# A change to a kernel

A Trainium2 kernel in raw Bass. Each change is traced through the code before it is run; then its result is given, and at the end why.

## The inputs

From the reference program:

~~~python
D_MODEL = 1024
BATCH = 1
SEQ = 512
DEPTH = 1
CHUNK = 64
BAND_PREV = 8
BAND = (BAND_PREV + 1) * CHUNK
REL_CLIP = 256
N_REL = REL_CLIP + CHUNK
W_A = D_MODEL // 2
HEAD_A = 64
H_A = W_A // HEAD_A
W_B = D_MODEL // 2
HEAD_B = 64
H_B = W_B // HEAD_B
DECAY_LORA = 64
A_LORA = 64
GATE_LORA = 128
D_FF = 4 * D_MODEL
ATT_COLS = 3 * W_A
RWKV_COLS = 3 * W_B + DECAY_LORA + A_LORA + GATE_LORA
GATE_COLS = 2 * D_MODEL
IN_COLS = ATT_COLS + RWKV_COLS + GATE_COLS
RMS_EPS = 1e-6
GN_EPS = HEAD_B * 1e-5
NEG_INF = -1e30
DEPTH_2 = 2
N_EVEN = (DEPTH_2 + 1) // 2
N_ODD = DEPTH_2 // 2
MIX_WIDTH = D_MODEL
HALF = MIX_WIDTH // 2
ML_HEADS = 4
ML_HD = HALF // ML_HEADS
ML_CHUNK = 64
FOX_HEADS = 8
FOX_HD = HALF // FOX_HEADS
FOX_QBLOCK = 128
SSM_HEADDIM = 64
SSM_HEADS = HALF // SSM_HEADDIM
SSM_GROUPS = 2
SSM_HPG = SSM_HEADS // SSM_GROUPS
SSM_STATE = 128
SSM_CONV = 4
SSM_CHUNK = 128
SSM_CONV_CH = HALF + 2 * SSM_GROUPS * SSM_STATE
POOL_WINDOWS = (2, 4, 8, 16)
FFN_CONV = 3
def setup_inputs(seed=0):
    out = dict(first_inputs(seed))
    for name, value in second_inputs(seed + 1).items():
        if name != "x":
            out[name + "_2"] = value
    return out
def setup_inputs(seed=0):
    import zlib
    import numpy as np
    out = dict(_drawn_inputs(seed))
    spreads = {}
    factors = {'ev_ml_norm_2': 8.0,
     'od_conv_b_2': 8.0,
     'od_d_skip_2': 8.0,
     'od_ssm_norm_2': 8.0,
     'od_pool_b_2': 8.0,
     'od_pool_scale_2': 2.824,
     'ffn_conv_b_2': 6.562}
    for name, (base, spread) in spreads.items():
        noise = np.random.default_rng([zlib.crc32(name.encode()), seed]).standard_normal(out[name].shape)
        drawn = base * np.exp(spread * noise) if base else spread * noise
        out[name] = __import__('jax').numpy.asarray(drawn.astype(out[name].dtype))
    for name, factor in factors.items():
        out[name] = (out[name] * factor).astype(out[name].dtype)
    return out
~~~

## The kernel

This version passes the check below. Parts that the changes do not touch are left out, as marked.

~~~python
from contextlib import ExitStack
import numpy as np
import concourse.bass as bass
from concourse import mybir
F32 = mybir.dt.float32
F32R = mybir.dt.float32r
BF16 = mybir.dt.bfloat16
I32 = mybir.dt.int32
ALU = mybir.AluOpType
ACT = mybir.ActivationFunctionType
AX_X = mybir.AxisListType.X
P = 128
T = 512
NT = T // P
D = 1024
KD = D // P
# ... lines 17 to 19 left out
HD = 64
ML_HEADS = 4
# ... lines 22 to 27 left out
RMS_EPS = 1e-6
LN_EPS = 1e-5
GN_EPS = HD * 1e-5
# ... lines 31 to 34 left out
EARLY_GATES = tuple((m, j) for m in range(3, 8) for j in range(2))
BAND_BESIDE = (("gate", 0),) + tuple(("turn", i) for i in range(4)) + tuple(
    ("gate", n) for n in range(1, len(EARLY_GATES)))
EVEN_FIRST = (("tile", 24), ("tile", 25), ("tile", 26), ("tile", 27), ("tile", 16), ("tile", 17), ("tile", 18),
              ("tile", 19), ("turn", 0), ("turn", 1), ("tile", 20), ("turn", 2), ("turn", 3), ("tile", 21),
              ("tile", 22), ("tile", 23))
EVEN_BESIDE = (("tile", 8), ("tile", 9), ("tile", 10), ("tile", 11), ("tile", 0), ("turn", 0), ("tile", 1),
               ("turn", 1), ("tile", 2), ("turn", 2), ("tile", 3), ("turn", 3), ("tile", 4), ("tile", 5),
               ("tile", 6), ("tile", 7), ("tile", 12), ("tile", 13), ("tile", 14), ("tile", 15)
# ... lines 44 to 49 stand in the diff
WORK = 50
VECTORS = [("pre_mix_g", 8), ("gate_bias", 16), ("shift_mu", 14), ("w0", 4), ("a0", 4), ("k_k", 4),
           ("k_a", 4), ("r_k", 4), ("ln_x_w", 4), ("ln_x_b", 4), ("post_mix_g", 8), ("pre_ffn_g", 8),
           ("post_ffn_g", 8), ("ev_b", 28), ("ev_bi", 1), ("ev_bf", 1), ("ev_bff", 1), ("ml_norm", 4),
           ("conv_w", 32), ("conv_b", 8), ("dt_bias", 1), ("a_log", 1), ("d_skip", 4), ("ssm_norm", 4),
# ... lines 55 to 57 left out
CONSTANTS = [("ident", 128), ("same_head", 128), ("levels", HD * (LEVELS - 2)),
             ("level0_t", HD), ("ident64", HD), ("mask4", 512), ("diag_qk", 128), ("diag_st", 128), ("inv_count", 64), ("eps", 3)]
def merge_order():
    order = [("gate", 0)]
# ... lines 62 to 66 left out
    at, out = 0, {}
# ... lines 68 to 71 left out
class Signal:
    def __init__(self, sem):
        self.sem, self.base = sem, 0
    def at(self, n):
        return self.base + n
    def close(self, n):
        self.base += n
class Chain:
    def __init__(self, sem):
        self.sem, self.n = sem, 0
# ... lines 82 to 85 left out
    def link(self, eng, ins):
        eng.wait_ge(self.sem, self.mark(ins))
class Weights:
    def __init__(self, raw, split, landed, high_done, low_done, unit_used, source, n_units):
        self.raw, self.split, self.landed, self.source, self.n_units = raw, split, landed, source, n_units
        self.high_done, self.low_done, self.unit_used = high_done, low_done, unit_used
        self.block, self.loaded, self.highs, self.lows, self.used = 0, 0, 0, 0, 0
        self.release = []
    def take(self, pe):
        unit, i = divmod(self.block, UNIT)
        if i == 0:
            pe.wait_ge(self.low_done, unit + 1)
        self.block += 1
        return [self.split[:, unit % SPLIT, half, i * P:(i + 1) * P] for half in range(2)]
    def free(self, ins, signal=None, n=0):
        if self.block % UNIT == 0:
            if signal is None:
                self.used += 1
                ins.then_inc(self.unit_used, 1)
                self.release.append((self.unit_used, self.used))
            else:
                self.release.append((signal.sem, signal.at(n)))
    def ahead(self):
        return min(self.n_units, len(self.release) + SPLIT - 1)
    def load(self, sp, upto=None):
        while self.loaded < (min(self.n_units, self.ahead() + RING) if upto is None else upto):
            u = self.loaded
            if u >= RING:
                sp.wait_ge(self.low_done, u - RING + 1)
            sp.dma_start(self.raw[:, u % RING, :], self.source[u]).then_inc(self.landed[u % RING], 16)
            self.loaded += 1
    def round_high(self, act, scalar, upto=None):
        while self.highs < (self.ahead() if upto is None else min(self.ahead(), upto)):
            u = self.highs
            act.wait_ge(self.landed[u % RING], 16 * (u // RING + 1))
            if u >= SPLIT:
                act.wait_ge(*self.release[u - SPLIT])
            scalar.activation(self.split[:, u % SPLIT, 0, :], self.raw[:, u % RING, :],
                              ACT.Copy).then_inc(self.high_done, 1)
            self.highs += 1
    def subtract_low(self, pool, gpsimd, upto=None):
        while self.lows < (self.ahead() if upto is None else min(self.ahead(), upto)):
            u = self.lows
            pool.wait_ge(self.high_done, u + 1)
            gpsimd.tensor_tensor(self.split[:, u % SPLIT, 1, :], self.raw[:, u % RING, :],
                                 self.split[:, u % SPLIT, 0, :].bitcast(F32), ALU.subtract
# ... lines 132 to 140 stand in the diff
        for signal, n in self.counts:
            signal.close(n)
def network(nc, x_t, vectors, constants, rel_rev, stream, bias_line, bias_rows, gate_rows, out_t):
    n_units = stream.shape[0]
    ctx = ExitStack()
    with ctx:
# ... lines 147 to 153 left out
        xs = sb("x_split", [P, 2, KD, T], F32R)
# ... lines 155 to 172 left out
        col = sb("col", [P, 128])
# ... lines 174 to 177 left out
        ps = ctx.enter_context(nc.psum_tensor("ps", [P, 8, T], F32))
        def v(name, i=0, n=1, rows=P):
            a = vec_cols[name][0] + i
            return vec[0:rows, a:a + n]
# ... lines 182 to 184 left out
        ident = c("ident")
        eps_of = {RMS_EPS: c("eps", 0, 1), LN_EPS: c("eps", 1, 1), GN_EPS: c("eps", 2, 1)}
        one = ones[:, 0:1]
        dve_chain = Chain(sem("dve_chain"))
# ... lines 189 to 194 left out
        wts = Weights(raw_units, split_units, [sem(f"unit_landed_{i}") for i in range(RING)], sem("unit_high"),
                      sem("unit_low"), sem("unit_used"), stream, n_units)
        tile_ready = Signal(sem("tile_ready"))
        tile_read = Signal(sem("tile_read"))
# ... lines 199 to 214 left out
        norm_pe = Signal(sem("norm_pe"))
        norm_act = Signal(sem("norm_act"))
        norm_dve = Signal(sem("norm_dve"))
        norm_pool = Signal(sem("norm_pool"))
        norm_high = Signal(sem("norm_high"))
        norm_low = Signal(sem("norm_low"))
        norm_low2 = Signal(sem("norm_low2"))
        side_pe, side_act, side_dve = Signal(sem("side_pe")), Signal(sem("side_act")), Signal(sem("side_dve"))
        V, S, TE, G = nc.vector, nc.scalar, nc.tensor, nc.gpsimd
        def bank(b, a=0, n=T, rows=slice(0, P)):
            return ps[rows, b, a:a + n]
        def tok(k, c0, n=P):
            return slice(c0 * P, c0 * P + n)
        def half(hh):
            return slice(HD * (hh % 2), HD * (hh % 2) + HD)
        def split_product(pe, out, n_k, rhs, signal, n, ready=None):
            for k in range(n_k):
                if ready is not None:
                    ready(pe, k)
                high, low = wts.take(pe)
                last = k == n_k - 1
                TE.matmul(out, high, rhs(0, k), start=(k == 0), stop=False)
                TE.matmul(out, high, rhs(1, k), start=False, stop=False)
                ins = TE.matmul(out, low, rhs(0, k), start=False, stop=last)
                wts.free(ins, signal if last else None, n)
# ... lines 240 to 266 stand in the diff
                    pe.wait_ge(prior.sem, prior.at(m - 3))
                split_product(pe, bank(m % 4), n_k, rhs, tile_ready, m + 1)
                if beside is not None:
                    beside(pe, m)
        def weight_programs(block, act=True, before=None):
# ... lines 272 to 287 left out
        def nothing(engine):
            pass
        def xt(t):
            return x[:, t, :]
        def wt(a):
            return lambda t: w[:, a + t, :]
# ... lines 294 to 339 stand in the diff
                if t < KD:
                    marks.append(dve_chain.mark(first(t)))
                if t >= 1:
                    dve.wait_ge(dve_chain.sem, marks[t - 1])
                    second(t - 1)
        def subtract_low(eng, src, t, sig):
            eng.tensor_tensor(xs[:, 1, t, :], src, xs[:, 0, t, :].bitcast(F32), ALU.subtract).then_inc(sig.sem, 1)
        def scale_dve(dve, gain, tmp, n_pe):
            def low(t):
                dve.wait_ge(norm_high.sem, norm_high.at(t + 1))
                subtract_low(V, w[:, tmp + t, :], t, norm_low)
            dve.wait_ge(norm_pe.sem, norm_pe.at(n_pe))
            for t in range(KD):
                V.scalar_tensor_tensor(w[:, tmp + t, :], xt(t), v(gain, t), bank(FACTOR), ALU.mult,
                                       ALU.mult).then_inc(norm_dve.sem, 1)
                if t % 2 == 0 and t:
                    low(t - 1)
            low(KD - 1)
        def scale_act(act, tmp, n_dve):
            for t in range(KD):
                act.wait_ge(norm_dve.sem, norm_dve.at(n_dve + t + 1))
                S.activation(xs[:, 0, t, :], w[:, tmp + t, :], ACT.Copy).then_inc(norm_high.sem, 1)
        def scale_pool(pool, tmp):
# ... lines 363 to 368 stand in the diff
            pe.wait_ge(norm_low2.sem, norm_low2.at(t // 2 + 1))
        def first_norm():
            SQS, SUM, TMP = 30, 38, 40
            def pe(p):
                p.wait_ge(con_landed, 16)
                p.wait_ge(norm_act.sem, norm_act.at(KD))
                p.wait_ge(norm_dve.sem, norm_dve.at(1))
                factor_pe(p, (w[:, SUM, :], w[:, SQS + KD - 1, :]), dve_n=2)
            def act(a):
                for t in range(KD):
                    if t % 2 == 0:
                        a.wait_ge(x_landed[t // 2], 16)
                    S.activation(w[:, SQS + t, :], xt(t), ACT.Square).then_inc(norm_act.sem, 1)
                a.wait_ge(con_landed, 16)
                factor_act(a, 1, RMS_EPS)
                wts.round_high(a, S, 2)
                scale_act(a, TMP, 2)
            def dve(d):
                for t in range(1, KD - 1):
                    d.wait_ge(norm_act.sem, norm_act.at(t + 1))
                    ins = V.tensor_tensor(w[:, SUM, :], w[:, SQS if t == 1 else SUM, :], w[:, SQS + t, :], ALU.add)
                    if t < KD - 2:
                        dve_chain.link(d, ins)
                ins.then_inc(norm_dve.sem, 1)
# ... lines 393 to 399 stand in the diff
            def scaled(t):
                return V.scalar_tensor_tensor(w[:, y0 + t, :], w[:, y0 + t, :], v(gain, t), bank(FACTOR), ALU.mult,
                                              ALU.mult)
            def added(t):
                V.tensor_tensor(xt(t), xt(t), w[:, y0 + t, :], ALU.add).then_inc(norm_dve.sem, 1)
            return scaled, added
        def post_mix_pre_ffn():
# ... lines 407 to 430 stand in the diff
                    ins = G.tensor_tensor(w[:, SUM, :], w[:, SQS if t == 1 else SUM, :], w[:, SQS + t, :], ALU.add)
                    if t < KD - 3:
# ... lines 433 to 486 stand in the diff
            SQS = 28
            dst = odd_split
            def pe(p):
                p.wait_ge(norm_act.sem, norm_act.at(4))
                factor_pe(p, [w[:, SQS + t, :] for t in range(4)])
            def act(a):
                def high(t):
                    S.activation(dst[:, 0, t, :], w[:, YS + t, :], ACT.Copy).then_inc(norm_high.sem, 1)
                for t in range(4):
                    a.wait_ge(dve_out2.sem, dve_out2.at(t + 1))
                    S.activation(w[:, SQS + t, :], w[:, YS + t, :], ACT.Square).then_inc(norm_act.sem, 1)
# ... lines 498 to 502 left out
                for t in range(4):
                    a.wait_ge(norm_dve.sem, norm_dve.at(t + 2))
                    high(t)
            def dve(d):
                def low(t, n):
                    d.wait_ge(norm_high.sem, norm_high.at(n))
                    V.tensor_tensor(dst[:, 1, t, :], w[:, YS + t, :], dst[:, 0, t, :].bitcast(F32),
                                    ALU.subtract).then_inc(norm_low.sem, 1)
                low(4, 1)
                low(5, 2)
                factor_dve(d, 5)
                d.wait_ge(norm_pe.sem, norm_pe.at(2))
                for t in range(4):
                    V.scalar_tensor_tensor(w[:, YS + t, :], w[:, YS + t, :], v("ssm_norm", t), bank(FACTOR), ALU.mult,
                                           ALU.mult).then_inc(norm_dve.sem, 1)
                low(6, 3)
# ... lines 519 to 527 stand in the diff
            n_banks = 4 * len(jobs)
            @block.tensor
            def _(pe):
                pe.wait_ge(read.sem, read.at(0))
                if scaled is not None:
# ... lines 533 to 557 left out
        def split_rows(dve, rows, n, tile, j, rest, rounded):
            left, part = w[0:n, rest, :], w[0:n, rounded, 0:256].bitcast(BF16)
# ... lines 560 to 587 left out
        def stage_qkv():
# ... lines 589 to 612 left out
            def _(act):
                before.act(act)
                for m in range(12):
                    wts.round_high(act, S, m + SPLIT)
                    act.wait_ge(tile_ready.sem, tile_ready.at(m + 1))
                    S.activation(w[:, Q1 + m, :], bank(m % 4), ACT.Copy,
                                 scale=HD ** -0.5 if m < 4 else 1.0).then_inc(read_act.sem, 1)
            @block.vector
            def _(dve):
# ... lines 622 to 624 left out
                V.tensor_copy(line[:, 0:REL_CLIP],
                              w[0:HEADS, 0, 0:1].to_broadcast([HEADS, REL_CLIP])).then_inc(dve_out.sem, 1)
# ... lines 627 to 645 left out
        def stage_band():
# ... lines 647 to 651 left out
            sums, negs = col[:, 64:96], col[:, 96:128]
# ... lines 653 to 669 left out
            def _(pe):
# ... lines 671 to 711 left out
                def dense(first, last):
                    for b, k in steps[first:last]:
# ... lines 714 to 722 left out
                        high, low = wts.take(pe)
# ... lines 724 to 838 left out
        AA, KK, GG, EE, AT, BO = 26, 30, 34, 38, 42, 46
        LW, CM = (18, 19, 22, 23), (20, 21, 24, 25)
        def stage_rwkv_in():
# ... lines 842 to 928 left out
            def decayed(dve, t):
# ... lines 930 to 932 left out
                last = dve_chain.mark(V.tensor_tensor(kk, kk, w[:, AA + t, :], ALU.mult))
# ... lines 934 to 1331 left out
        def stage_merge():
            GA, MG = 24, 28
            SQS = 38
            norms = col[:, 64:96]
            by_head = c("same_head")[:, 0::HD]
            order = [(kind, m, j) for kind, m in merge_order() for j in range(2)
# ... lines 1338 to 1345 left out
            def part(a):
# ... lines 1347 to 1361 left out
            def norm_spread(pe):
                pe.wait_ge(norm_dve.sem, norm_dve.at(5))
                for t in range(4):
                    for i in range(NT):
                        for h in range(2):
                            at = 8 * t + 2 * i + h
                            ins = TE.matmul(bank(4 + t, i * P, P, half(h)), norms[:, at:at + 1].to_broadcast([P, HD]),
                                            ident, start=True, stop=True)
# ... lines 1370 to 1403 left out
            def _(act):
                def high_in(t):
                    S.activation(mix_split[:, 0, t, :], w[:, t, :], ACT.Copy).then_inc(norm_high.sem, 1)
# ... lines 1407 to 1409 left out
                for t in range(4):
                    act.wait_ge(norm_dve.sem, norm_dve.at(t + 1))
                    S.activation(w[:, SQS + t, :], w[:, YB + t, :], ACT.Square).then_inc(norm_act.sem, 1)
                wts.round_high(act, S, u0 + 1 + SPLIT)
                act.wait_ge(norm_pe.sem, norm_pe.at(5))
                S.activation(norms, bank(4, 0, 32), ACT.Sqrt, scale=1.0 / HD,
                             bias=eps_of[GN_EPS]).then_inc(norm_act.sem, 1)
                wts.round_high(act, S, u0 + 2 + SPLIT)
                for t in range(4):
                    act.wait_ge(norm_dve.sem, norm_dve.at(6 + t))
                    high_in(YB + t)
                for kind, m in merge_order():
                    if kind == "gate":
                        for j in range(2):
                            slot = 2 * (m % 2) + j
                            if (m, j) in EARLY_GATES:
                                act.wait_ge(gate_landed[slot], 16 * loads_of[m, j])
                                S.activation(w[:, GA + slot, :], w[:, GA + slot, :], ACT.Sigmoid,
                                             bias=v("gate_bias", 8 * j + m)).then_inc(read_act.sem, 1)
# ... lines 1429 to 1433 left out
                            S.activation(w[:, GA + 2 * (m % 2) + j, :], bank_of(kind, m, j),
                                         ACT.Sigmoid, bias=v("gate_bias", 8 * j + m)).then_inc(read_act.sem, 1)
# ... lines 1436 to 1442 left out
            def _(dve):
                def low_in(t, n):
                    dve.wait_ge(norm_high.sem, norm_high.at(n))
                    V.tensor_tensor(mix_split[:, 1, t, :], w[:, t, :], mix_split[:, 0, t, :].bitcast(F32),
                                    ALU.subtract).then_inc(norm_low.sem, 1)
                y = [w[:, YB + t, :] for t in range(4)]
                for t in range(4):
                    dve.wait_ge(norm_pe.sem, norm_pe.at(t + 1))
                    V.scalar_tensor_tensor(y[t], bank(4 + t), -1.0 / HD, y[t], ALU.mult,
                                           ALU.add).then_inc(norm_dve.sem, 1)
                for t in range(4):
                    low_in(YA + t, t + 1)
                dve.wait_ge(norm_act.sem, norm_act.at(5))
                V.reciprocal(norms, norms).then_inc(norm_dve.sem, 1)
                normed, bonus = [], []
                for t in range(4):
                    dve.wait_ge(norm_pe.sem, norm_pe.at(6 + t))
# ... lines 1460 to 1465 left out
                for t in range(4):
                    dve.wait_ge(dve_chain.sem, bonus[t])
                    V.tensor_tensor(y[t], y[t], w[:, GG + t, :], ALU.mult).then_inc(norm_dve.sem, 1)
                for t in range(4):
                    low_in(YB + t, 5 + t)
                for m in range(KD):
# ... lines 1472 to 1480 left out
                    V.tensor_tensor(mg, mg, gb, ALU.add).then_inc(dve_out.sem, 1)
                    dve.wait_ge(high_out.sem, high_out.at(m + 1))
                    V.tensor_tensor(merged_split[:, 1, m, :], mg, merged_split[:, 0, m, :].bitcast(F32),
                                    ALU.subtract).then_inc(low_out.sem, 1)
# ... lines 1485 to 1496 left out
        def stage_linear(n_k, src, mode, out=None, sums=None, before=None, prior=tile_read, scaled=False,
                         ready=split_ready):
            centre = sums == "both"
            out = xt if mode == "residual" else out
            block0, u0 = wts.block, wts.highs
            shift = 1 if centre else 0
            pe0, act0, dve0 = (0 if before is None else before.count(sig) for sig in (norm_pe, norm_act, norm_dve))
            def squares_added(k):
                return norm_dve.at(dve0 + max(k, 1) + shift)
            @block.tensor
            def _(pe):
                def first_mean(p):
                    p.wait_ge(tile_read.sem, tile_read.at(1))
                    TE.matmul(bank(FACTOR), w[:, NEG_MEAN, 0:P], xt(0), start=True,
                              stop=True).then_inc(norm_pe.sem, 1)
# ... lines 1512 to 1519 stand in the diff
                    else:
                        pe.wait_ge(prior.sem, prior.at(m - 3))
                    split_product(pe, bank(m % 4), n_k, src, tile_ready, m + 1, ready if m == 0 else None)
            weight_programs(block, act=False, before=before)
            @block.scalar
            def _(act):
                if before is not None:
                    wts.round_high(act, S, u0 + 1)
                    before.act(act)
                for m in range(KD):
                    wts.round_high(act, S, (block0 + (m + 1) * n_k) // UNIT + SPLIT)
                    for t in () if sums is None or m == 0 else (0, 1) if m == 1 else (m,):
                        if centre and t == 0:
                            act.wait_ge(norm_dve.sem, norm_dve.at(dve0 + 1))
                        else:
                            act.wait_ge(tile_read.sem, tile_read.at(t + 1))
                        if t >= 2:
                            act.wait_ge(norm_dve.sem, squares_added(t - 2))
                        S.activation(w[:, SQ + t % 2, :], out(t), ACT.Square).then_inc(norm_act.sem, 1)
            @block.vector
            def _(dve):
                def add_square(k):
                    dve.wait_ge(norm_act.sem, norm_act.at(act0 + k + 1))
                    a = w[:, SQ if k == 1 else SQ_SUM, :]
                    V.tensor_tensor(w[:, SQ_SUM, :], a, w[:, SQ + k % 2, :], ALU.add).then_inc(norm_dve.sem, 1)
                    dve.wait_ge(norm_dve.sem, squares_added(k))
# ... lines 1546 to 1549 left out
                for m in range(KD):
# ... lines 1551 to 1555 left out
                    if sums is not None and m >= 2:
                        add_square(m - 1)
                    dve.wait_ge(tile_ready.sem, tile_ready.at(m + 1))
                    if mode == "residual" and m == 0 and not scaled:
                        ins = V.scalar_tensor_tensor(xt(m), xt(m), ALPHA, bank(m % 4), ALU.mult, ALU.add)
                    elif mode == "copy":
                        ins = V.tensor_copy(out(m), bank(m % 4))
                    else:
                        ins = V.tensor_tensor(out(m), out(m), bank(m % 4), ALU.add)
                    ins.then_inc(tile_read.sem, 1)
# ... lines 1566 to 1584 stand in the diff
                before.close()
        def stage_relu2_up(before=None, prior=None):
            n_tiles = FF1 // 2
            RL, SQ = 32, 34
            u0 = wts.block // UNIT
            @block.tensor
            def _(pe):
                product(pe, n_tiles, KD, of(xs), read_act, before, prior=prior)
            weight_programs(block, act=False, before=before)
            @block.scalar
            def _(act):
                def high(m):
                    act.wait_ge(dve_out.sem, dve_out.at(m + 1))
                    S.activation(hidden1[:, 0, m, :], w[:, SQ + m % 2, :], ACT.Copy).then_inc(high_out.sem, 1)
# ... lines 1599 to 1609 left out
            def _(dve):
                if before is not None:
                    before.dve(dve)
                for m in range(n_tiles):
# ... lines 1614 to 1617 left out
                    V.tensor_tensor(hidden1[:, 1, m, :], q, hidden1[:, 0, m, :].bitcast(F32),
                                    ALU.subtract).then_inc(low_out.sem, 1)
# ... lines 1620 to 1632 left out
        def stage_even_in():
# ... lines 1634 to 1658 left out
            def gates_act(act, m):
                if m == 5:
                    for j, n in ((1, 4), (2, 8)):
# ... lines 1662 to 1664 left out
                        S.activation(tmp, tmp, ACT.Ln, bias=ones[0:n, 0:1]).then_inc(side_act.sem, 1)
            def gates_dve(dve, m):
# ... lines 1667 to 1683 left out
                if m == 6:
                    V.tensor_tensor(row(0, 4), row(0, 4), row(1, 4), ALU.subtract).then_inc(side_dve.sem, 1)
# ... lines 1686 to 1692 left out
                elif m == 14:
                    dve.wait_ge(side_pe.sem, side_pe.at(3))
                    dve_chain.link(dve, V.tensor_copy(col[:, 16:32], bank(7, 0, 16)))
            @block.tensor
            def _(pe):
                before.pe(pe)
# ... lines 1699 to 1705 stand in the diff
                    if kind == "tile":
                        split_product(pe, bank(n % 4), KD, of(xs), tile_ready, n + 1)
                    else:
                        turn_token(24, m, n % 4).then_inc(tile_ready.sem, 1)
                    gates_pe(pe, n)
            weight_programs(block, act=False, before=before)
            @block.vector
            def _(dve):
                before.dve(dve)
                for n, (kind, m) in enumerate(EVEN_FIRST):
# ... lines 1716 to 1722 left out
            def _(act):
                wts.round_high(act, S, u0 + SPLIT)
                before.act(act)
                tiles = 0
# ... lines 1727 to 1739 left out
        def stage_even_mix():
# ... lines 1741 to 1747 left out
            sums, negs, lows = (col[:, a:a + 32] for a in (64, 96, 48))
# ... lines 1749 to 1784 left out
            def _(pe):
# ... lines 1786 to 1865 left out
                def dense(first, last):
                    for b, k in steps[first:last]:
# ... lines 1868 to 1876 left out
                        high, low = wts.take(pe)
# ... lines 1878 to 1918 left out
            def _(dve):
# ... lines 1920 to 1950 left out
                def centre(i):
                    s = ml_cols(sums, i)
                    out, vals = by_head(divided[i % 2]), by_head(value_bank(i))
                    mean, var = col[:, 4:4 + ML_HEADS], col[:, 8:8 + ML_HEADS]
# ... lines 1955 to 2034 left out
            def _(act):
                def pair_exps(p):
                    if p >= 2:
                        act.wait_ge(pe_out.sem, pe_out.at(2 * p - 2))
                    for hh in range(2):
                        at = 2 * p + hh
                        act.wait_ge(dve_out.sem, dve_out.at(at + 1))
                        S.activation(forget_e[p % 2][hh][:, 0:width(p)], bank(SCORE + hh, 0, width(p)), ACT.Exp,
                                     bias=negs[:, at:at + 1], accum_out=sums[:, at:at + 1]).then_inc(act_out.sem, 1)
# ... lines 2044 to 2050 left out
                def exps(n):
# ... lines 2052 to 2054 left out
                    S.activation(e[n % 2][:, 0:width(n)], bank(SCORE + n % 2, 0, width(n)), ACT.Exp,
                                 bias=negs[:, n:n + 1]).then_inc(act_out.sem, 1)
# ... lines 2057 to 2064 left out
                def root(i):
                    act.wait_ge(var_out.sem, var_out.at(i + 1))
                    S.activation(col[:, 12:12 + ML_HEADS], col[:, 8:8 + ML_HEADS], ACT.Sqrt, scale=1.0 / P,
                                 bias=eps_of[LN_EPS]).then_inc(side_act.sem, 1)
# ... lines 2069 to 2143 left out
        def stage_conv_ffn_up(layer):
# ... lines 2145 to 2155 left out
            def _(act):
# ... lines 2157 to 2164 left out
                for m in range(2 * FF2):
# ... lines 2166 to 2169 left out
                    S.activation(w[:, y0 + m % 4, :], bank(m % 4), ACT.Identity, scale=taps(m)[2],
                                 bias=v("ffn_b", layer * 44 + (m % 2) * FF2 + m // 2)).then_inc(act_out.sem, 1)
# ... lines 2172 to 2208 left out
        def stage_odd_in():
# ... lines 2210 to 2282 left out
            def _(act):
                wts.round_high(act, S, u0 + SPLIT)
                before.act(act)
                for n, m in enumerate(ODD_ORDER):
# ... lines 2287 to 2291 left out
                    if m >= 4:
                        act.wait_ge(tile_ready.sem, tile_ready.at(n + 1))
                        S.activation(w[:, m, :], bank(n % 4), ACT.Identity, scale=v("conv_w", 24 + m - 4),
                                     bias=v("conv_b", m - 4)).then_inc(act_out.sem, 1)
# ... lines 2296 to 2397 left out
        def stage_last():
            last = layer_norm("ln2", 1, split=False)
# ... lines 2400 to 2416 left out
        steps = [
# ... lines 2418 to 2430 left out
            ("even_out", lambda: stage_linear(KH, mlstm_half, "residual", sums="both", scaled=True,
                                              ready=lambda pe, k: pe.wait_ge(norm_low.sem, norm_low.at(0)))),
# ... lines 2433 to 2478 left out
        at, k = cols[name]
# ... lines 2480 to 2518 left out
        at, k = cols[name]
# ... lines 2520 to 2557 left out
~~~

## The check

Each version is built for the chip and then run in the instruction-level simulator with its race detector on. The run must end, and the outputs must be finite and agree with the reference within bounds. A version can fail by a data race, a semaphore race, a deadlock, NaN or inf, wrong values, a read of memory that it has not written, or a refusal by the build. The simulator fills memory that was never written with NaN and refuses most reads of bytes that still belong to an earlier tile.

## Change 1, to the kernel above

~~~diff
--- before.py
+++ after.py
@@ -44,6 +44,7 @@
                ) + tuple(("out", m) for m in range(8))
 EVEN_ORDER = [m for kind, m in EVEN_FIRST + EVEN_BESIDE if kind == "tile"]
 LEVELS = 7
+AT_FIRST, APART = 3, 2
 UNIT = 8
 RING = 3
 SPLIT = 3
@@ -132,9 +133,10 @@
                                  ).then_inc(self.low_done, 1)
             self.lows += 1
 class Before:
-    def __init__(self, pe, act, dve, pool, ready, counts, order=tuple(range(KD))):
+    def __init__(self, pe, act, dve, pool, high, ready, counts, order=tuple(range(KD))):
         self.order = order
-        self.pe, self.act, self.dve, self.pool, self.ready, self.counts = pe, act, dve, pool, ready, counts
+        self.pe, self.act, self.dve, self.pool, self.counts = pe, act, dve, pool, counts
+        self.high, self.ready = high, ready
     def count(self, signal):
         return sum(n for sig, n in self.counts if sig is signal)
     def close(self):
@@ -240,27 +242,44 @@
             ins.then_inc(signal.sem, 1)
         def first_products(pe, rhs, before):
             unit = wts.block // UNIT
-            for i, k in enumerate(before.order):
-                before.ready(pe, k)
-                for m in range(2):
-                    if i == 0:
-                        pe.wait_ge(wts.low_done, unit + m + 1)
-                    high, low = (wts.split[:, (unit + m) % SPLIT, h, k * P:(k + 1) * P] for h in range(2))
-                    last = i == UNIT - 1
-                    TE.matmul(bank(m), high, rhs(0, k), start=(i == 0), stop=False)
-                    TE.matmul(bank(m), high, rhs(1, k), start=False, stop=False)
-                    ins = TE.matmul(bank(m), low, rhs(0, k), start=False, stop=last)
-                    if last:
-                        wts.block += UNIT
-                        wts.free(ins, tile_ready, m + 1)
-                        ins.then_inc(tile_ready.sem, 1)
+            def weights(m, k):
+                return (wts.split[:, (unit + m) % SPLIT, h, k * P:(k + 1) * P] for h in range(2))
+            def high_part(m, i):
+                k = before.order[i]
+                if i == 0:
+                    pe.wait_ge(wts.low_done, unit + m + 1)
+                high, low = weights(m, k)
+                TE.matmul(bank(m), high, rhs(0, k), start=(i == 0), stop=False)
+                TE.matmul(bank(m), low, rhs(0, k), start=False, stop=False)
+            def low_part(m, i):
+                k = before.order[i]
+                high, _ = weights(m, k)
+                return TE.matmul(bank(m), high, rhs(1, k), start=False, stop=(i == UNIT - 1))
+            for i in range(UNIT - APART):
+                before.high(pe, before.order[i])
+                for m in range(AT_FIRST):
+                    high_part(m, i)
+                before.ready(pe, before.order[i])
+                for m in range(AT_FIRST):
+                    low_part(m, i)
+            for m in range(AT_FIRST):
+                for i in range(UNIT - APART, UNIT):
+                    if m == 0:
+                        before.high(pe, before.order[i])
+                    high_part(m, i)
+                    if m == 0:
+                        before.ready(pe, before.order[i])
+                    ins = low_part(m, i)
+                wts.block += UNIT
+                wts.free(ins, tile_ready, m + 1)
+                ins.then_inc(tile_ready.sem, 1)
         def product(pe, n_tiles, n_k, rhs, read, before=None, beside=None, prior=None):
             if before is not None:
                 before.pe(pe)
                 first_products(pe, rhs, before)
                 if beside is not None:
                     beside(pe, 1)
-            for m in range(0 if before is None else 2, n_tiles):
+            for m in range(0 if before is None else AT_FIRST, n_tiles):
                 if m >= 4:
                     pe.wait_ge(read.sem, read.at(m - 3))
                 elif prior is not None:
@@ -294,46 +313,46 @@
         SQ_SUM, X_SUM, SQ, NEG_MEAN = 46, 47, 48, 45
         LAST_SQ = SQ + (KD - 1) % 2
         FACTOR, MEAN, SUMS = 7, 6, 5
-        def after_linear(pe):
-            pe.wait_ge(tile_read.sem, tile_read.at(0))
+        def column_sums(pe, a, tiles):
+            for i in range(NT):
+                for j, tile in enumerate(tiles):
+                    ins = TE.matmul(bank(SUMS, a + i, 1), tile[:, tok(0, i)], one, start=(j == 0),
+                                    stop=(j == len(tiles) - 1))
+            ins.then_inc(norm_pe.sem, 1)
+        def spread_columns(pe, b, at):
+            for i in range(NT):
+                ins = TE.matmul(bank(b, i * P, P), col[:, at + i:at + i + 1].to_broadcast([P, P]), ident,
+                                start=True, stop=True)
+            ins.then_inc(norm_pe.sem, 1)
+        def factor_pe(pe, squares, dve_n=1):
+            column_sums(pe, 4, squares)
+            pe.wait_ge(norm_dve.sem, norm_dve.at(dve_n))
+            spread_columns(pe, FACTOR, 8)
+        def factor_act(act, n_pe, eps, mean_of=D):
+            act.wait_ge(norm_pe.sem, norm_pe.at(n_pe))
+            S.activation(col[:, 8:12], bank(SUMS, 4, 4), ACT.Sqrt, scale=1.0 / mean_of,
+                         bias=eps_of[eps]).then_inc(norm_act.sem, 1)
+        def factor_dve(dve, n_act):
+            dve.wait_ge(norm_act.sem, norm_act.at(n_act))
+            V.reciprocal(col[:, 8:12], col[:, 8:12]).then_inc(norm_dve.sem, 1)
+        def root_after_linear(act, eps, n_dve):
+            act.wait_ge(norm_dve.sem, norm_dve.at(n_dve))
+            S.activation(col[:, 8:12], col[:, 4:8], ACT.Sqrt, bias=eps_of[eps]).then_inc(norm_act.sem, 1)
+        def squares_after_linear(pe):
+            pe.wait_ge(norm_dve.sem, norm_dve.at(0))
+            column_sums(pe, 4, (w[:, SQ_SUM, :],))
             pe.wait_ge(norm_act.sem, norm_act.at(0))
-            pe.wait_ge(norm_dve.sem, norm_dve.at(0))
-        def factor_pe(pe, squares, sums=(), dve_n=1):
-            for a, tiles in ((0, sums), (4, squares)):
-                for i in range(NT):
-                    for j, tile in enumerate(tiles):
-                        ins = TE.matmul(bank(SUMS, a + i, 1), tile[:, tok(0, i)], one, start=(j == 0),
-                                        stop=(j == len(tiles) - 1))
-            ins.then_inc(norm_pe.sem, 1)
-            pe.wait_ge(norm_dve.sem, norm_dve.at(dve_n))
-            for b, at in ((FACTOR, 8), (MEAN, 4)) if sums else ((FACTOR, 8),):
-                for i in range(NT):
-                    ins = TE.matmul(bank(b, i * P, P), col[:, at + i:at + i + 1].to_broadcast([P, P]), ident,
-                                    start=True, stop=True)
-            ins.then_inc(norm_pe.sem, 1)
-        def factor_act(act, n_pe, eps, centre=False, n_dve=0, mean_of=D):
-            if centre:
-                act.wait_ge(norm_dve.sem, norm_dve.at(n_dve))
-                S.activation(col[:, 8:12], col[:, 4:8], ACT.Sqrt, bias=eps_of[eps]).then_inc(norm_act.sem, 1)
-            else:
-                act.wait_ge(norm_pe.sem, norm_pe.at(n_pe))
-                S.activation(col[:, 8:12], bank(SUMS, 4, 4), ACT.Sqrt, scale=1.0 / mean_of,
-                             bias=eps_of[eps]).then_inc(norm_act.sem, 1)
-        def factor_dve(dve, n_act, centre=False):
-            mean, var, r = col[:, 0:4], col[:, 4:8], col[:, 8:12]
-            if centre:
-                dve.wait_ge(norm_pe.sem, norm_pe.at(1))
-                dve_chain.link(dve, V.tensor_scalar(mean, bank(SUMS, 0, 4), -1.0 / D, None, ALU.mult))
-                dve_chain.link(dve, V.tensor_tensor(var, mean, mean, ALU.mult))
-                dve_chain.link(dve, V.scalar_tensor_tensor(var, bank(SUMS, 4, 4), 1.0 / D, var, ALU.mult,
-                                                           ALU.subtract))
-                V.tensor_scalar(var, var, 0.0, None, ALU.max).then_inc(norm_dve.sem, 1)
-            dve.wait_ge(norm_act.sem, norm_act.at(n_act))
-            ins = V.reciprocal(r, r)
-            if centre:
-                dve_chain.link(dve, ins)
-                ins = V.tensor_tensor(var, mean, r, ALU.mult)
-            ins.then_inc(norm_dve.sem, 1)
+            column_sums(pe, 8, (w[:, LAST_SQ, :],))
+            pe.wait_ge(norm_dve.sem, norm_dve.at(2))
+            spread_columns(pe, FACTOR, 8)
+        def mean_square_dve(dve):
+            square = col[:, 4:8]
+            dve.wait_ge(norm_pe.sem, norm_pe.at(1))
+            dve_chain.link(dve, V.tensor_scalar(square, bank(SUMS, 4, 4), 1.0 / D, None, ALU.mult))
+            dve.wait_ge(norm_pe.sem, norm_pe.at(2))
+            V.scalar_tensor_tensor(square, bank(SUMS, 8, 4), 1.0 / D, square, ALU.mult, ALU.add
+                                   ).then_inc(norm_dve.sem, 1)
+            factor_dve(dve, 1)
         def in_pairs(dve, first, second):
             marks = []
             for t in range(KD + 1):
@@ -363,6 +382,8 @@
             for t in range(0, KD, 2):
                 pool.wait_ge(norm_high.sem, norm_high.at(t + 1))
                 subtract_low(G, w[:, tmp + t, :], t, norm_low2)
+        def high_scaled(pe, t):
+            pe.wait_ge(norm_high.sem, norm_high.at(t + 1))
         def ready_scaled(pe, t):
             if t:
                 pe.wait_ge(norm_low.sem, norm_low.at((t + 1) // 2))
@@ -393,7 +414,8 @@
                 factor_dve(d, KD + 1)
                 d.wait_ge(vec_landed, 16)
                 scale_dve(d, "pre_mix_g", TMP, 2)
-            return Before(pe=pe, act=act, dve=dve, pool=lambda p: scale_pool(p, TMP), ready=ready_scaled,
+            return Before(pe=pe, act=act, dve=dve, pool=lambda p: scale_pool(p, TMP), high=high_scaled,
+                          ready=ready_scaled,
                           counts=((norm_pe, 2), (norm_act, KD + 1), (norm_dve, 2 + KD), (norm_high, KD),
                                   (norm_low, KD // 2), (norm_low2, KD // 2)))
         def add_normed(y0, gain):
@@ -407,24 +429,23 @@
             SQS, SUM, TMP = 8, 16, 20
             scaled, added = add_normed(0, "post_mix_g")
             def pe(p):
-                after_linear(p)
-                factor_pe(p, (w[:, SQ_SUM, :], w[:, LAST_SQ, :]))
+                squares_after_linear(p)
                 p.wait_ge(norm_act.sem, norm_act.at(1 + KD))
                 p.wait_ge(norm_pool.sem, norm_pool.at(1))
-                factor_pe(p, (w[:, SUM, :], w[:, SQS + KD - 2, :], w[:, SQS + KD - 1, :]), dve_n=KD + 2)
+                factor_pe(p, (w[:, SUM, :], w[:, SQS + KD - 2, :], w[:, SQS + KD - 1, :]), dve_n=KD + 3)
             def act(a):
-                factor_act(a, 1, RMS_EPS)
+                root_after_linear(a, RMS_EPS, 1)
                 for t in range(KD):
-                    a.wait_ge(norm_dve.sem, norm_dve.at(t + 2))
+                    a.wait_ge(norm_dve.sem, norm_dve.at(t + 3))
                     S.activation(w[:, SQS + t, :], xt(t), ACT.Square).then_inc(norm_act.sem, 1)
-                factor_act(a, 3, RMS_EPS)
-                scale_act(a, TMP, KD + 2)
+                factor_act(a, 4, RMS_EPS)
+                scale_act(a, TMP, KD + 3)
             def dve(d):
-                factor_dve(d, 1)
-                d.wait_ge(norm_pe.sem, norm_pe.at(2))
+                mean_square_dve(d)
+                d.wait_ge(norm_pe.sem, norm_pe.at(3))
                 in_pairs(d, scaled, added)
                 factor_dve(d, KD + 2)
-                scale_dve(d, "pre_ffn_g", TMP, 4)
+                scale_dve(d, "pre_ffn_g", TMP, 5)
             def pool(p):
                 for t in range(1, KD - 2):
                     p.wait_ge(norm_act.sem, norm_act.at(t + 2))
@@ -433,54 +454,75 @@
                         pool_chain.link(p, ins)
                 ins.then_inc(norm_pool.sem, 1)
                 scale_pool(p, TMP)
-            return Before(pe=pe, act=act, dve=dve, pool=pool, ready=ready_scaled,
-                          counts=((norm_pe, 4), (norm_act, KD + 2), (norm_dve, 2 * KD + 2), (norm_pool, 1),
+            return Before(pe=pe, act=act, dve=dve, pool=pool, high=high_scaled, ready=ready_scaled,
+                          counts=((norm_pe, 5), (norm_act, KD + 2), (norm_dve, 2 * KD + 3), (norm_pool, 1),
                                   (norm_high, KD), (norm_low, KD // 2), (norm_low2, KD // 2)))
         def post_ffn():
             scaled, added = add_normed(36, "post_ffn_g")
             def act(a):
-                factor_act(a, 1, RMS_EPS)
+                root_after_linear(a, RMS_EPS, 1)
                 for t in range(KD):
-                    a.wait_ge(norm_dve.sem, norm_dve.at(t + 2))
+                    a.wait_ge(norm_dve.sem, norm_dve.at(t + 3))
                     S.activation(xs[:, 0, t, :], xt(t), ACT.Copy).then_inc(norm_high.sem, 1)
             def dve(d):
-                factor_dve(d, 1)
-                d.wait_ge(norm_pe.sem, norm_pe.at(2))
+                mean_square_dve(d)
+                d.wait_ge(norm_pe.sem, norm_pe.at(3))
                 in_pairs(d, scaled, added)
             def pool(p):
                 for t in range(KD):
                     p.wait_ge(norm_high.sem, norm_high.at(t + 1))
                     subtract_low(G, xt(t), t, norm_low2)
-            def pe(p):
-                after_linear(p)
-                factor_pe(p, (w[:, SQ_SUM, :], w[:, LAST_SQ, :]))
-            return Before(pe=pe, act=act, dve=dve,
-                          pool=pool, ready=lambda p, t: p.wait_ge(norm_low2.sem, norm_low2.at(t + 1)),
-                          counts=((norm_pe, 2), (norm_act, 1), (norm_dve, KD + 1), (norm_high, KD), (norm_low2, KD)))
+            return Before(pe=squares_after_linear, act=act, dve=dve, pool=pool, high=high_scaled,
+                          ready=lambda p, t: p.wait_ge(norm_low2.sem, norm_low2.at(t + 1)),
+                          counts=((norm_pe, 3), (norm_act, 1), (norm_dve, KD + 2), (norm_high, KD), (norm_low2, KD)))
         def layer_norm(name, layer, split=True):
             def pe(p):
-                after_linear(p)
-                factor_pe(p, (w[:, SQ_SUM, :], w[:, LAST_SQ, :]), sums=(w[:, X_SUM, :], xt(KD - 1)), dve_n=2)
+                p.wait_ge(norm_dve.sem, norm_dve.at(-1))
+                column_sums(p, 4, (w[:, SQ_SUM, :],))
+                p.wait_ge(norm_dve.sem, norm_dve.at(0))
+                column_sums(p, 0, (w[:, X_SUM, :],))
+                p.wait_ge(norm_act.sem, norm_act.at(0))
+                column_sums(p, 8, (w[:, LAST_SQ, :],))
+                p.wait_ge(norm_dve.sem, norm_dve.at(1))
+                spread_columns(p, MEAN, 0)
+                p.wait_ge(norm_dve.sem, norm_dve.at(3))
+                spread_columns(p, FACTOR, 8)
             def act(a):
-                factor_act(a, 0, LN_EPS, centre=True, n_dve=1)
+                root_after_linear(a, LN_EPS, 2)
                 for t in range(KD):
-                    g, b = (v(name + part, KD * layer + t) for part in ("_g", "_b"))
-                    a.wait_ge(norm_dve.sem, norm_dve.at(t + 3))
+                    b = v(name + "_b", KD * layer + t)
+                    a.wait_ge(norm_dve.sem, norm_dve.at(t + 4))
                     if split:
-                        S.activation(xs[:, 0, t, :], xt(t), ACT.Identity, scale=g, bias=b).then_inc(norm_high.sem, 1)
-                    S.activation(xt(t), xt(t), ACT.Identity, scale=g, bias=b).then_inc(norm_act.sem, 1)
+                        S.activation(xs[:, 0, t, :], xt(t), ACT.Identity, bias=b).then_inc(norm_high.sem, 1)
+                    S.activation(xt(t), xt(t), ACT.Identity, bias=b).then_inc(norm_act.sem, 1)
             def dve(d):
-                factor_dve(d, 1, centre=True)
+                mean, var = col[:, 0:4], col[:, 4:8]
                 d.wait_ge(norm_pe.sem, norm_pe.at(2))
-                in_pairs(d, lambda t: V.tensor_tensor(xt(t), xt(t), bank(FACTOR), ALU.mult),
-                         lambda t: V.tensor_tensor(xt(t), xt(t), bank(MEAN), ALU.add).then_inc(norm_dve.sem, 1))
+                V.tensor_scalar(mean, bank(SUMS, 0, 4), -1.0 / D, None, ALU.mult).then_inc(norm_dve.sem, 1)
+                d.wait_ge(norm_dve.sem, norm_dve.at(1))
+                dve_chain.link(d, V.tensor_tensor(var, mean, mean, ALU.mult))
+                dve_chain.link(d, V.scalar_tensor_tensor(var, bank(SUMS, 4, 4), 1.0 / D, var, ALU.mult, ALU.subtract))
+                d.wait_ge(norm_pe.sem, norm_pe.at(3))
+                dve_chain.link(d, V.scalar_tensor_tensor(var, bank(SUMS, 8, 4), 1.0 / D, var, ALU.mult, ALU.add))
+                V.tensor_scalar(var, var, 0.0, None, ALU.max).then_inc(norm_dve.sem, 1)
+                factor_dve(d, 1)
+                def centred(t):
+                    if t == 0:
+                        d.wait_ge(norm_pe.sem, norm_pe.at(4))
+                    return V.tensor_tensor(xt(t), xt(t), bank(MEAN), ALU.add)
+                def scaled(t):
+                    if t == 0:
+                        d.wait_ge(norm_pe.sem, norm_pe.at(5))
+                    V.scalar_tensor_tensor(xt(t), xt(t), v(name + "_g", KD * layer + t), bank(FACTOR), ALU.mult,
+                                           ALU.mult).then_inc(norm_dve.sem, 1)
+                in_pairs(d, centred, scaled)
             def pool(p):
                 for t in range(KD):
                     p.wait_ge(norm_act.sem, norm_act.at(t + 2))
                     p.wait_ge(norm_high.sem, norm_high.at(t + 1))
                     subtract_low(G, xt(t), t, norm_low2)
-            counts = ((norm_pe, 2), (norm_act, 1 + KD), (norm_dve, 2 + KD))
-            return Before(pe=pe, act=act, dve=dve, pool=pool,
+            counts = ((norm_pe, 5), (norm_act, 1 + KD), (norm_dve, 3 + KD))
+            return Before(pe=pe, act=act, dve=dve, pool=pool, high=high_scaled,
                           ready=lambda p, t: p.wait_ge(norm_low2.sem, norm_low2.at(t + 1)),
                           counts=counts + ((norm_high, KD), (norm_low2, KD)) if split else counts)
         def ssm_norm():
@@ -519,9 +561,14 @@
                 low(7, 4)
                 for t in range(4):
                     low(t, t + 5)
+            def place(t):
+                return t + 5 if t < 4 else t - 3
+            def high_ready(p, t):
+                p.wait_ge(norm_high.sem, norm_high.at(place(t)))
             def ready(p, t):
-                p.wait_ge(norm_low.sem, norm_low.at(t + 5 if t < 4 else t - 3))
-            return Before(pe=pe, act=act, dve=dve, pool=nothing, ready=ready, order=(4, 5, 6, 7, 0, 1, 2, 3),
+                p.wait_ge(norm_low.sem, norm_low.at(place(t)))
+            return Before(pe=pe, act=act, dve=dve, pool=nothing, high=high_ready, ready=ready,
+                          order=(4, 5, 6, 7, 0, 1, 2, 3),
                           counts=((norm_pe, 2), (norm_act, 5), (norm_dve, 5), (norm_high, KD), (norm_low, KD),
                                   (dve_out2, 4)))
         def to_token_major(jobs, read, scaled=None):
@@ -1512,8 +1559,8 @@
                 if before is not None:
                     before.pe(pe)
                     first_products(pe, src, before)
-                for m in range(0 if before is None else 2, KD):
-                    if m == 2 and centre:
+                for m in range(0 if before is None else AT_FIRST, KD):
+                    if m == (2 if before is None else AT_FIRST) and centre:
                         first_mean(pe)
                     if m >= 4:
                         pe.wait_ge(tile_read.sem, tile_read.at(m - 3))
@@ -1566,19 +1613,22 @@
                     if centre and m == 0:
                         dve.wait_ge(norm_pe.sem, norm_pe.at(pe0 + 1))
                         V.tensor_tensor(xt(0), xt(0), bank(FACTOR), ALU.add).then_inc(norm_dve.sem, 1)
-                    if centre and 1 <= m < KD - 1:
+                    if centre and m >= 1:
                         dve.wait_ge(tile_read.sem, tile_read.at(m + 1))
                         if m == 1:
                             dve.wait_ge(norm_dve.sem, norm_dve.at(dve0 + 1))
-                        dve_chain.link(dve, V.tensor_tensor(w[:, X_SUM, :], xt(0) if m == 1 else w[:, X_SUM, :],
-                                                            xt(m), ALU.add))
+                        ins = V.tensor_tensor(w[:, X_SUM, :], xt(0) if m == 1 else w[:, X_SUM, :], xt(m), ALU.add)
+                        if m < KD - 1:
+                            dve_chain.link(dve, ins)
+                        else:
+                            ins.then_inc(norm_dve.sem, 1)
             if before is None and ready is split_ready:
                 low_out.close(n_k)
             tile_ready.close(KD)
             tile_read.close(KD)
             if sums is not None:
                 norm_act.close(KD)
-                norm_dve.close(KD - 2 + shift)
+                norm_dve.close(KD - 2 + 2 * shift)
             if centre:
                 norm_pe.close(1)
             if before is not None:
@@ -1699,7 +1749,7 @@
                 first_products(pe, of(xs), before)
                 gates_pe(pe, 1)
                 for n, (kind, m) in enumerate(EVEN_FIRST):
-                    if n < 2:
+                    if n < AT_FIRST:
                         continue
                     if n >= 4:
                         pe.wait_ge(tile_read.sem, tile_read.at(n - 3))
~~~

### Trace

1. Hunks in order.
 - Constants: `AT_FIRST, APART = 3, 2`.
 - `Before` gains `high`.
 - `first_products` now opens three tiles (banks 0 to 2, three units of `wts.split`). It issues high-half products first and finishes the last two k per tile. `product` resumes at m=3.
 - Norm helpers: `after_linear` goes. `column_sums`, `spread_columns`, `root_after_linear`, `squares_after_linear` and `mean_square_dve` arrive. They touch bank SUMS=5 columns 0:12, bank FACTOR=7, bank MEAN=6, `col[:, 0:12]`, `norm_pe`, `norm_act` and `norm_dve`.
 - `high_scaled`, then `first_norm`, `post_mix_pre_ffn`, `post_ffn`, `layer_norm` and `ssm_norm`: new `high`, and new counts in `post_mix_pre_ffn`, `post_ffn` and `layer_norm`. `layer_norm` moves the gain to the vector engine.
 - `stage_linear`: mean at m=3 when there is a `before`; `X_SUM` takes the eighth tile; `norm_dve.close` grows by one.
 - `stage_even_in`: skips n<3.

2. `first_products`, weights. Three units sit in slots (unit+m)%3, and SPLIT=3 holds exactly three. Can unit+2 arrive before any tile ends? `round_high` for u waits `release[u - SPLIT]`, which for unit+2 is the unit before this stage, already consumed. In `stage_linear` the scalar engine rounds to `u0 + 1`, runs `before.act`, then at m=0 goes to block0//8+4. Unit+2 comes before unit+3, and only unit+3 waits for `tile_ready` 1. In `first_norm`, `round_high(a, S, 2)` leaves unit 2 until after `scale_act`; `stage_qkv` then calls `round_high(act, S, 0 + SPLIT)` before its first `tile_ready` wait. `scale_act` waits only for `norm_dve`, and no product feeds that. The tensor queue therefore waits longer but closes no cycle in the printed lines. The gpsimd body of `weight_programs` is left out.

3. `first_products`, arithmetic. For i=0, `high_part` gives start=True on banks 0, 1 and 2 in turn; each is a separate bank, so no group clears another's bits. For i=3 each bank gets high·high, low·high, high·low. For i=6 and 7 each tile completes alone, and `low_part` at i=7 carries stop=True. `unit` is fixed before `wts.block += UNIT`, so the slots stay right. `free` appends three releases, tile_ready 1, 2 and 3. Operands are the same kinds as before. The sum is complete.

4. Bank 2 is now written without `prior.at(-1)`. After a linear stage, tile 6 held bank 2 and tile 7 bank 3. `pe.wait_ge(norm_act.sem, norm_act.at(0))` follows Square of tile 7, which waited for `tile_read` 8, so every bank read is done. The same wait replaces the lost `tile_read.at(0)`. For `ssm_norm` the preceding stage's bank lines are left out, so nothing is claimed there.

5. Counts. `post_mix_pre_ffn`: vector increments are 1 (mean square), 2 (reciprocal), 3 to 10 (added), 11 (second reciprocal, KD+3), 12 to 19 (2·KD+3 = 19). Tensor: two column sums, spread 3, sum 4, spread 5; `scale_dve` waits for 5. Scalar: root 1, squares 2 to 9, root 10 = KD+2. `post_ffn`: tensor 3, vector 2+8. `layer_norm`: tensor 5, vector 1+1+1+8 = 11, and the scalar engine waits t+4. All agree.

6. `stage_linear` with centre: the mean add is 1, squares k=1..6 reach 7, the last `X_SUM` is 8, and close is 6+2=8. At m=7 `add_square(6)` precedes the `X_SUM` add, so `at(-1)` is the square sum and `at(0)` the full sum. `first_mean` moves after three tiles; the vector engine waits for it at m=0 and the tensor queue reaches it needing only `tile_read` 1. No cycle.

7. Does the split of the column sums keep the tensor engine off bank 5 while it is read? In `squares_after_linear`:
 `column_sums(pe, 4, (w[:, SQ_SUM, :],))` writes bank 5 columns 4:8 and makes `norm_pe` 1. Then `pe.wait_ge(norm_act.sem, norm_act.at(0))` and `column_sums(pe, 8, (w[:, LAST_SQ, :],))` writes bank 5 columns 8:12, making `norm_pe` 2.
 In `mean_square_dve`: `dve.wait_ge(norm_pe.sem, norm_pe.at(1))`, then `V.tensor_scalar(square, bank(SUMS, 4, 4), ...)` reads bank 5 columns 4:8.
 The read starts on `norm_pe` 1. The second four matmuls start on Square of tile 7. Is either ordered behind the other? The matmuls' wait names only the scalar engine's Square, which depends on `tile_read` 8, a vector instruction ahead of this read. The vector read waits only for the first sums; its wait for `norm_pe` 2 comes after it, before the second read. Neither chain contains the other access. If Square is already done, the tensor engine runs straight into columns 8:12 while the vector engine reads 4:8.

8. Disjoint columns do not excuse that. The Trainium skill's PSUM page states that a tensor write and a vector read on one bank and 32-partition quadrant collide even at disjoint columns, that the hardware neither arbitrates nor stalls, and that ordering must go by bank. Both accesses cover all 128 partitions of bank 5. The old code avoided this: `factor_pe` wrote every column before its single increment, and readers waited for it.

9. `layer_norm` repeats it. The vector engine waits for `norm_pe.at(2)` and reads `bank(SUMS, 0, 4)` and then `bank(SUMS, 4, 4)`, while `column_sums(p, 8, ...)` after that increment waits only for `norm_act.at(0)`. The third sum is waited for only by the later read of 8:12.

10. Rest of the norms. `layer_norm` values: x plus the negative mean, times gain and factor, plus bias; variance is SQ_SUM/D − mean² + last/D. This matches. `in_pairs` chains centred to scaled through `marks`. The `high` waits follow each rounding: `norm_high.at(t + 1)`, and `place` gives 1 to 4 for t=4..7 and 5 to 8 for t=0..3, matching `low`.

11. `stage_even_in`: EVEN_FIRST entries 0 to 2 are tiles 24 to 26, so the three products match. `gates_pe(pe, 1)` still runs but `gates_pe(pe, 2)` no longer does, and `product` likewise skips `beside(pe, 2)`. Their bodies are left out, so whether m=2 mattered cannot be settled.

12. Weighing: values, counts and weight slots hold in the printed lines. The unordered access to PSUM bank 5 is structural on every schedule and is met first in `post_mix_pre_ffn`, before the even stage's unseen gate calls. The forecast is a data race report: tensor writes to bank 5 columns 8:12 against the vector read of columns 4:8. The remaining doubt is whether the detector judges by bank or by bytes.

Verdict before the run: it fails with a data race (chance of passing: 24 in 100).

### Result

The version failed with a data race.

~~~text
PsumBankConflict: PSUM bank conflict (core 0): PE WRITE(ps) and the earlier DVE READ(ps) both use PSUM bank 5, partitions 0-31, and nothing orders them: the earlier instruction is DVE instruction #519 and engine PE is only synchronized with DVE instructions through #518.
Prior Instruction I-6566 : DVE TensorScalarPtr wait:S[norm_pe]>=12 out=[dt.float32@col_set+4:[[128, 128], [1, 4]]] in=[dt.float32@ps_set+2564:[[4096, 128], [1, 4]], 0.0009765625] op0=AluOpType.mult reverse0=False op1=AluOpType.bypass reverse1=False apply_transpose=False is_tensor_scalar_addr=False is_scalar_tensor_tensor=False is_tensor_tensor_scan=False negate_second_output=False  update:S[dve_chain]++1
Current Instruction I-5846 :  PE Matmult wait:S[norm_act]>=22 out=[dt.float32@ps_set+2568:[[4096, 128], [1, 1]]] in=[dt.float32@ones_set:[[512, 128], [1, 1]], dt.float32@work_set+25088:[[25600, 128], [1, 128]]] start_tensor_calc=True stop_tensor_calc=True tile_size=(128, 128) tile_position=(0, 0) 
~~~

## Trying a fix

Step 7 found it, in `post_mix_pre_ffn`: DVE I-6566, `wait:S[norm_pe]>=12`, is `mean_square_dve`'s first read of bank 5 columns 4:8; PE I-5846, `wait:S[norm_act]>=22`, is the `LAST_SQ` sum into column 8. Step 9 names the `layer_norm` twin, mended too.

~~~diff
--- before.py
+++ after.py
@@ -314,8 +314,8 @@
         LAST_SQ = SQ + (KD - 1) % 2
         FACTOR, MEAN, SUMS = 7, 6, 5
-        def column_sums(pe, a, tiles):
+        def column_sums(pe, a, tiles, b=SUMS):
             for i in range(NT):
                 for j, tile in enumerate(tiles):
-                    ins = TE.matmul(bank(SUMS, a + i, 1), tile[:, tok(0, i)], one, start=(j == 0),
+                    ins = TE.matmul(bank(b, a + i, 1), tile[:, tok(0, i)], one, start=(j == 0),
                                     stop=(j == len(tiles) - 1))
             ins.then_inc(norm_pe.sem, 1)
@@ -343,5 +343,5 @@
             column_sums(pe, 4, (w[:, SQ_SUM, :],))
             pe.wait_ge(norm_act.sem, norm_act.at(0))
-            column_sums(pe, 8, (w[:, LAST_SQ, :],))
+            column_sums(pe, 8, (w[:, LAST_SQ, :],), FACTOR)
             pe.wait_ge(norm_dve.sem, norm_dve.at(2))
             spread_columns(pe, FACTOR, 8)
@@ -351,5 +351,5 @@
             dve_chain.link(dve, V.tensor_scalar(square, bank(SUMS, 4, 4), 1.0 / D, None, ALU.mult))
             dve.wait_ge(norm_pe.sem, norm_pe.at(2))
-            V.scalar_tensor_tensor(square, bank(SUMS, 8, 4), 1.0 / D, square, ALU.mult, ALU.add
+            V.scalar_tensor_tensor(square, bank(FACTOR, 8, 4), 1.0 / D, square, ALU.mult, ALU.add
                                    ).then_inc(norm_dve.sem, 1)
             factor_dve(dve, 1)
@@ -483,5 +483,5 @@
                 column_sums(p, 0, (w[:, X_SUM, :],))
                 p.wait_ge(norm_act.sem, norm_act.at(0))
-                column_sums(p, 8, (w[:, LAST_SQ, :],))
+                column_sums(p, 8, (w[:, LAST_SQ, :],), FACTOR)
                 p.wait_ge(norm_dve.sem, norm_dve.at(1))
                 spread_columns(p, MEAN, 0)
@@ -504,5 +504,5 @@
                 dve_chain.link(d, V.scalar_tensor_tensor(var, bank(SUMS, 4, 4), 1.0 / D, var, ALU.mult, ALU.subtract))
                 d.wait_ge(norm_pe.sem, norm_pe.at(3))
-                dve_chain.link(d, V.scalar_tensor_tensor(var, bank(SUMS, 8, 4), 1.0 / D, var, ALU.mult, ALU.add))
+                dve_chain.link(d, V.scalar_tensor_tensor(var, bank(FACTOR, 8, 4), 1.0 / D, var, ALU.mult, ALU.add))
                 V.tensor_scalar(var, var, 0.0, None, ALU.max).then_inc(norm_dve.sem, 1)
                 factor_dve(d, 1)
~~~

The last sums move to bank 7, so the early reads own bank 5. Earlier bank 7 reads precede `norm_act.at(0)`, and `spread_columns` rewrites bank 7 only after the reciprocal, `norm_dve` 2 or 3, which follows the read of 8:12. Counts stay. Bank 6 would not do: `layer_norm` spreads the mean there early. What remains open is the unseen gate calls for tile 2 and the left-out pool programs, which the first fault may have hidden. Chance of passing: 77 in 100.

The patched version passed the check.

The run confirms that bank 7 carries the last sums in order and that the gate calls and pool programs left open in the forecast hide no second fault; the patched version was not run on a chip. The patch cures the fault, adds no wait and gives up nothing of the change: the early reads may still overlap the last sums, now in different banks. The `layer_norm` lines were not tested alone.

## Why change 1 failed

The deciding rule is the Trainium skill's PSUM page: accesses by two engines must be ordered by bank × quadrant, and disjoint columns do not help. In the earlier kernel `factor_pe` wrote all of its sums before the increment that released the reader, so no sum could meet a read.

A chip would be exposed too when the accesses overlap: the page gives `PSUM_COLLISION` and mostly wrong read data. Not run.

The trace in hindsight. The forecast was right. Step 7 decided it, finding the exact pair, and step 8 supplied the bank rule, though its "single increment" is only the one for the sums: the old `factor_pe` has a second one after its spreads.

The result settles step 12's doubt: the detector judges by bank, since columns 4:8 and 8 do not overlap. It also confirms `post_mix_pre_ffn` as first: by the printed counts and the waits of `stage_merge`, 2+9+1 = 12 for `norm_pe` and 9+5+8 = 22 for `norm_act`.

Step 9's second fault, in `layer_norm`, is real by the code but is not named by the message; the patched version removes it. Steps 2, 4 and 11 left open the gpsimd programs, the banks before `ssm_norm` and the skipped `gates_pe(pe, 2)`. The patch touches none of these, and the patched version passed the check.

To carry over. When a group of PSUM sums is split so that a reader starts on the first increment, check that each later matmul into the same bank and quadrants is ordered with that read, by one wait or a chain of waits, even where the columns differ.
